# A change to a kernel

A Trainium2 kernel in raw Bass. Each change is traced through the code before it is run; then its result is given, and at the end why.

## The inputs

From the reference program:

~~~python
D_MODEL = 1024
BATCH = 1
SEQ = 1024
DEPTH = 1
HEAD_DIM = 64
H_GROUP = D_MODEL // 128
W_GROUP = H_GROUP * HEAD_DIM
N_GROUPS = 3
D_MIX = N_GROUPS * W_GROUP
D_IN = N_GROUPS * 4 * W_GROUP + H_GROUP
CHUNK = 64
N_LEFT_CHUNKS = 8
BAND = (N_LEFT_CHUNKS + 1) * CHUNK
REL_CLIP = 128
Q_BLOCK = 128
EPS = 1e-6
kernel_name = "hymba_style_sb_chunk_fox_hybrid"
_drawn_inputs = setup_inputs
def setup_inputs(seed: int = 0) -> dict:
    key = jax.random.key(seed)
    ks = jax.random.split(key, 10)
    f32 = jnp.float32
    x = jax.random.normal(ks[0], (BATCH, SEQ, D_MODEL), f32)
    norm_g = 1.0 + 0.02 * jax.random.normal(ks[1], (DEPTH, D_MODEL), f32)
    w_in = jax.random.normal(ks[2], (DEPTH, D_MODEL, D_IN), f32) * D_MODEL ** -0.5
    b_forget = 3.0 + 0.5 * jax.random.normal(ks[3], (DEPTH, H_GROUP), f32)
    q_norm_ch = 1.0 + 0.02 * jax.random.normal(ks[4], (DEPTH, HEAD_DIM), f32)
    k_norm_ch = 1.0 + 0.02 * jax.random.normal(ks[5], (DEPTH, HEAD_DIM), f32)
    q_norm_fox = 1.0 + 0.02 * jax.random.normal(ks[6], (DEPTH, HEAD_DIM), f32)
    k_norm_fox = 1.0 + 0.02 * jax.random.normal(ks[7], (DEPTH, HEAD_DIM), f32)
    rel_bias = 0.5 * jax.random.normal(ks[8], (DEPTH, H_GROUP, 2 * REL_CLIP + 1), f32)
    w_out = jax.random.normal(ks[9], (DEPTH, D_MIX, D_MODEL), f32) * D_MIX ** -0.5
    return {"x": x, "norm_g": norm_g, "w_in": w_in, "b_forget": b_forget,
            "q_norm_ch": q_norm_ch, "k_norm_ch": k_norm_ch,
            "q_norm_fox": q_norm_fox, "k_norm_fox": k_norm_fox,
            "rel_bias": rel_bias, "w_out": w_out}
def setup_inputs(seed=0):
    import zlib
    import numpy as np
    out = dict(_drawn_inputs(seed))
    spreads = {}
    factors = {'norm_g': 6.671,
     'q_norm_ch': 8.0,
     'k_norm_ch': 8.0,
     'q_norm_fox': 8.0,
     'k_norm_fox': 8.0,
     'rel_bias': 3.834}
    for name, (base, spread) in spreads.items():
        noise = np.random.default_rng([zlib.crc32(name.encode()), seed]).standard_normal(out[name].shape)
        drawn = base * np.exp(spread * noise) if base else spread * noise
        out[name] = __import__('jax').numpy.asarray(drawn.astype(out[name].dtype))
    for name, factor in factors.items():
        out[name] = (out[name] * factor).astype(out[name].dtype)
    return out
~~~

## The kernel

This version passes the check below. Parts that the changes do not touch are left out, as marked.

~~~python
from contextlib import ExitStack
import numpy as np
import concourse.bass as bass
from concourse import mybir
F32 = mybir.dt.float32
F32R = mybir.dt.float32r
ALU = mybir.AluOpType
ACT = mybir.ActivationFunctionType
AX = mybir.AxisListType
P = 128
SEQ = 1024
DM = 1024
HD = 64
HG = 8
WG = HG * HD
NGROUP = 3
# ... lines 17 to 19 left out
WIN = 5
EPS = 1e-6
BIG = 1e30
KT = DM // P
TT = SEQ // P
HALF = 512
PAIRS = 12
PPG = 4
NB = PAIRS * 16
UNITS = NB // 4
REVW = P * WIN + P
GRP = (1, 2, 0)
NORMED = 2 * PPG
NSOFT = NORMED * 16
FW = HG
QKV = 3 * P
TOKW = FW + QKV
WP = TOKW + P
# ... lines 38 to 41 left out
def ktile(j):
    return GRP[j // PPG] * PPG + j % PPG
# ... lines 44 to 53 left out
    k0, nb = window(n)
# ... lines 55 to 68 left out
def banks(u):
    first = group(4 * u)
    if u % 2 == 0:
        return [[(0, 0, 4)], [(1, 1, 3), (3, 3, 1)], [(2, 2, 2)]]
    if first == 1:
        return [[(3, 0, 4)], [(4, 0, 4)], [(2, 0, 3), (0, 0, 1)], [(5, 1, 3), (7, 3, 1)], [(1, 0, 2), (6, 2, 2)]]
    return [[(k, 0, 4)] for k in range(5)] + [[(5, 1, 3), (7, 3, 1)], [(6, 2, 2)]]
# ... lines 76 to 86 stand in the diff
def item_cost(step):
    kind = step[0]
# ... lines 89 to 94 left out
    if kind == "values":
        return sum(2 * max(109, 57.5 * c) for _, _, c in banks(step[1])[step[2]])
# ... lines 97 to 106 stand in the diff
        if at == r:
            found.append([(kind, j, *rest)])
    if j + 1 < PAIRS:
        for (kind, *rest), at in NEXT.items():
            if at == r and (kind != "sq" or j + 1 < NORMED):
                found.append([(kind, j + 1, *rest)])
    if r == 8 and j + 1 < NORMED:
        found.append([("bias", j + 1, 0)])
    if r == 0 and 0 < j < NORMED:
        found.append([("bias", j, 1)])
    if j == 0 and r in (0, 4):
# ... lines 118 to 141 stand in the diff
    for i in range(2 * FIRST_T):
        for k in range(MF):
# ... lines 144 to 168 stand in the diff
                steps += [("norm", 0, 0), ("vsplit", 0, 0, 0)]
            if i == 5:
                steps += [("bias", 0, 0), ("bias", 0, 1), ("heads", 0, 0, 0)]
            if i == 6:
                steps += [("vsplit", 0, 1, 0)]
            if i == 7:
                steps += [("sq", 0, 1)]
        else:
# ... lines 177 to 184 stand in the diff
        blocks = []
        for r in range(16):
            n = 16 * j + r
# ... lines 188 to 203 left out
            more = extras(j, r)
# ... lines 205 to 209 left out
            if n < NSOFT:
                items.append([("rescale", n)])
# ... lines 212 to 222 stand in the diff
                    more, cost, mark = fill[0]
                    if at + cost / 2 > target or (at < hold and i + 1 < len(items)):
                        break
                    fill.pop(0)
                    for s in more:
                        if s[0] != "weights":
                            steps.append(s)
                    at += cost
                    if mark:
                        hold = at + REST[mark]
# ... lines 233 to 247 stand in the diff
    for b in range(1, nb):
        seq += [("turn", last, b), ("values", last, b - 1)]
    seq.append(("values", last, nb - 1))
    k = 0
    for i, s in enumerate(seq):
        steps.append(s)
        k1 = 11 * (i + 1) // len(seq)
# ... lines 255 to 268 left out
PLAN = plan()
def turns_of(step):
    return {"x": 2, "heads": 1, "turn": 1, "forget": 1}.get(step[0], 0)
TURN0 = {}
_t = 0
# ... lines 274 to 287 stand in the diff
for _i, _s in enumerate(CHUNKS):
    _slot = _i if _i < KT else (0, 1, 8)[_i % 3]
    CSLOT.append(_slot)
# ... lines 291 to 301 stand in the diff
    return last_turn(("turn", u, len(banks(u)) - 1))
def build(nc, x, norm_g, w_in, b_forget, q_norm_ch, k_norm_ch, q_norm_fox, k_norm_fox, rel_bias, w_out, out):
    decay_d = nc.dram_tensor("decay_scratch", (HG, SEQ), F32).ap()
    rev_d = nc.dram_tensor("bias_scratch", (HG, REVW), F32).ap()
    skew_d = nc.dram_tensor("skew_scratch", (HG, P, REVW), F32).ap()
    mix_d = nc.dram_tensor("mixed_scratch", (2, DMIX, SEQ), F32).ap()
    with ExitStack() as ctx:
        def sb(name, shape, dt=F32):
            return ctx.enter_context(nc.sbuf_tensor(name, shape, dt))
        def sem(name):
            return ctx.enter_context(nc.semaphore(name))
        big = sb("big", [P, 2 * KT * SEQ + 2 * KT * WP], F32R)
        hT = [big[:, i * KT * SEQ:(i + 1) * KT * SEQ].rearrange("p (k s) -> p k s", k=KT) for i in range(2)]
# ... lines 315 to 322 stand in the diff
        piece = [raw_flat[:, i * HALF:(i + 1) * HALF] for i in range(6)]
        stack = sb("stack", [P, 2, 3, SEQ], F32R)
        vst = sb("vst", [P, 3, TT, P], F32R)
        qks = sb("qks", [P, TT, 2 * P])
        qks_flat = qks[:, :, :].rearrange("p a b -> p (a b)")
        gate = sb("gate", [P, 2, SEQ])
# ... lines 329 to 341 left out
        gcol = sb("gcol", [P, KT])
        gain = sb("gain", [P, NGROUP])
        wfr = sb("wfr", [P, KT, FW])
        bf = sb("bf", [HG, 1])
        carry = sb("carry", [HG, 1])
        psS = ctx.enter_context(nc.psum_tensor("psS", [P, 2, 2 * HALF], F32))
        psT = ctx.enter_context(nc.psum_tensor("psT", [P, 2, HALF], F32))
        psO = ctx.enter_context(nc.psum_tensor("psO", [P, HALF], F32))
        psP = ctx.enter_context(nc.psum_tensor("psP", [P, HALF], F32))
        wplace = [wraw[:, 0, :], wraw[:, 1, :]] + [raw_flat[:, i * HALF:(i + 1) * HALF] for i in range(6)] + [wraw[:, 2, :]]
# ... lines 352 to 360 left out
            (7, vst[:, :, :, :].rearrange("p a b c -> p (a b c)")))}
# ... lines 362 to 368 stand in the diff
        s_gcol = sem("s_gcol")
        s_gain = sem("s_gain")
        s_x = [sem(f"s_x{i}") for i in range(TT)]
        s_xsq = sem("s_xsq")
        s_ms = sem("s_ms")
        s_rs = sem("s_rs")
        s_xn = sem("s_xn")
        s_wld = [sem(f"s_wld{i}") for i in range(9)]
        s_whi = sem("s_whi")
        s_wlo = sem("s_wlo")
        s_wfl = sem("s_wfl")
# ... lines 380 to 382 left out
        s_turn = sem("s_turn")
# ... lines 384 to 390 stand in the diff
        s_sq = sem("s_sq")
        s_sum = sem("s_sum")
        s_ss = sem("s_ss")
        s_rn = sem("s_rn")
        s_qn = sem("s_qn")
        s_qc = sem("s_qc")
        s_vhi = sem("s_vhi")
        s_vlo = sem("s_vlo")
# ... lines 399 to 409 left out
        s_prod = sem("s_prod")
# ... lines 411 to 421 left out
        s_fl = sem("s_fl")
# ... lines 423 to 430 stand in the diff
        s_full3 = sem("s_fulllast")
# ... lines 432 to 447 left out
        def _(sp):
            def load_chunk(c):
                if c >= len(CHUNKS):
                    return
                step = CHUNKS[c]
                if step[0] == "weights":
# ... lines 454 to 461 stand in the diff
                    dst = wplace[CSLOT[c]]
                if CPRIOR[c] >= 0:
                    sp.wait_ge(s_wlo, CPRIOR[c] + 1)
                sp.dma_start(dst, src).then_inc(s_wld[CSLOT[c]], 16)
# ... lines 466 to 468 left out
            load_chunk(0)
            load_chunk(1)
            load_x(1)
            for c in range(2, KT):
# ... lines 473 to 484 stand in the diff
                    sp.dma_start(rev_d, rev_row).then_inc(s_revd, 16)
                    sp.wait_ge(s_revd, 16)
                    for hd in range(2):
                        sp.dma_start(skew_d[hd], rev_d[hd:hd + 1, :].broadcast_to([P, REVW])).then_inc(s_skew, 16)
# ... lines 489 to 491 left out
                if kind == "bias":
# ... lines 493 to 499 left out
                    if j < PPG:
                        if j == 1 and s == 0:
                            sp.wait_ge(s_skew, 16 * HG)
                        src = bass.AP(skew_d[hd].tensor, hd * P * REVW + P - 1, [[REVW - 1, P], [1, P * WIN]])
# ... lines 504 to 511 left out
                if kind == "mix":
# ... lines 513 to 516 left out
                    sp.dma_start(mix_d[0, rows, u * HALF:(u + 1) * HALF], mst[:, :]).then_inc(s_mix[u], 16)
                    sp.dma_start(mix_d[1, rows, u * HALF:(u + 1) * HALF],
# ... lines 519 to 540 stand in the diff
                            sp.dma_start(resid[t], x[0, t * P:(t + 1) * P, :]).then_inc(s_res3, 16)
# ... lines 542 to 581 left out
        def _(pool):
            nc.gpsimd.memset(ident_raw, 0.0).then_inc(s_const, 1)
            pool.wait_ge(s_const, 1)
            nc.gpsimd.affine_select(out=ident_raw, in_=ident_raw, compare_op=ALU.not_equal, fill=1.0,
                                    base=0, pattern=[[-1, P]], channel_multiplier=1).then_inc(s_const, 1)
            nc.gpsimd.memset(mhalf[:, :], -0.5).then_inc(s_const, 1)
            nc.gpsimd.memset(mask_raw, 0.0).then_inc(s_const, 1)
            pool.wait_ge(s_const, 4)
# ... lines 590 to 596 stand in the diff
                    pool.wait_ge(done[POOL_BEHIND[step][0]], POOL_BEHIND[step][1])
                if kind == "square":
                    _, t = step
                    pool.wait_ge(s_ms, t + 1)
                    nc.gpsimd.tensor_tensor(xs[:, t, 1:2], xs[:, t, 0:1], mhalf[:, 0:1], ALU.pow).then_inc(s_rs, 1)
                if kind == "sq":
                    _, j, u = step
# ... lines 604 to 609 stand in the diff
                    for s in range(2):
                        pool.wait_ge(s_turn, last_turn(("heads", j - 1, s, u)))
                    nc.gpsimd.tensor_copy(qk_out(0, u), qk_raw(0, u))
                    nc.gpsimd.tensor_copy(qk_out(1, u), qk_raw(1, u)).then_inc(s_qc, 1)
                if kind == "gather":
                    _, u = step
                    j, s, h = u // 4, u // 2 % 2, u % 2
                    rows, cols = slice(s * HD, (s + 1) * HD), slice(h * HALF, (h + 1) * HALF)
                    pool.wait_ge(s_gate, 2 * j + h + 1)
                    pool.wait_ge(s_os, u + 1)
                    nc.gpsimd.tensor_tensor(gate[rows, j % 2, cols], gate[rows, j % 2, cols], otmp[rows, :],
                                            ALU.mult).then_inc(s_prod, 1)
        @block.scalar
# ... lines 623 to 628 stand in the diff
                kind = step[0]
                if kind == "square":
                    _, t = step
                    act.wait_ge(s_x[t], 16)
                    if t:
# ... lines 634 to 641 stand in the diff
                            for g, (q, k) in enumerate(((q_norm_ch, k_norm_ch), (q_norm_fox, k_norm_fox))):
# ... lines 643 to 653 left out
                if kind == "constants":
                    act.wait_ge(s_const, 5)
                    nc.scalar.activation(mask[:, :], mask_raw, ACT.Copy).then_inc(s_identr, 1)
                if kind == "weights":
                    _, j, k = step
                    c = CHUNK[step]
# ... lines 660 to 669 stand in the diff
                if kind == "wout":
# ... lines 671 to 678 stand in the diff
                                         ACT.Copy).then_inc(s_whi, 1)
# ... lines 680 to 686 stand in the diff
                            act.wait_ge(s_vlo, VSPLIT[j - 1, s, u] + 1)
                        if j - 1 < NORMED:
                            act.wait_ge(s_qn, 2 * (j - 1) + u + 1)
                        else:
                            act.wait_ge(s_qc, 2 * (j - 1 - NORMED) + u + 1)
                        if j == 1:
                            act.wait_ge(s_turn, last_turn(("forget", u)))
# ... lines 694 to 714 stand in the diff
                    if j:
                        for s in range(2):
                            act.wait_ge(s_turn, last_turn(("heads", j - 1, s, u)))
                    nc.scalar.activation(qks[:, 4 * u:4 * u + 4, :], raw[:, 4 * u:4 * u + 4, FW:FW + 2 * P],
                                         ACT.Square).then_inc(s_sq, 1)
                if kind == "heads":
# ... lines 721 to 723 left out
                    cols = slice(u * HALF, (u + 1) * HALF)
# ... lines 725 to 729 left out
                    nc.scalar.activation(stack[0:HD, s, 0, cols], psT[0:HD, m % 2, :], ACT.Copy,
                                         scale=gain[0:HD, g:g + 1])
# ... lines 732 to 809 left out
        def _(dve):
            for step in PLAN:
# ... lines 812 to 832 left out
                if kind == "x":
                    _, t = step
                    for u in range(2):
# ... lines 836 to 838 left out
                        nc.vector.tensor_tensor(hT[1][:, ks, q], psT[:, m % 2, :].rearrange("p (k q) -> p k q", k=4),
                                                hT[0][:, ks, q].bitcast(F32), ALU.subtract).then_inc(s_evac, 1)
                if kind == "weights":
# ... lines 842 to 854 stand in the diff
                                            ALU.subtract).then_inc(s_wf, 1)
                if kind == "wout":
                    c = CHUNK[step]
                    pos, half = wout_at(step[1])
                    dve.wait_ge(s_whi, c + 1)
                    cols = slice(half * HALF, (half + 1) * HALF)
                    nc.vector.tensor_tensor(wo[1][:, pos, cols], wplace[CSLOT[c]], wo[0][:, pos, cols].bitcast(F32),
                                            ALU.subtract).then_inc(s_wlo, 1)
                if kind == "gate":
# ... lines 864 to 871 stand in the diff
                    half = ms[:, 16 * u:16 * u + 16]
                    dve.wait_ge(s_sq, i + 1)
                    nc.vector.tensor_reduce(half, qks[:, 4 * u:4 * u + 4, :].rearrange("p t (f c) -> p (t f) c", f=4),
                                            AX.X, ALU.add).then_inc(s_sum, 1)
                    dve.wait_ge(s_sum, i + 1)
                    nc.vector.tensor_scalar(half, half, 1.0 / HD, EPS, ALU.mult, ALU.add).then_inc(s_ss, 1)
                if kind == "norm" and step[1] < NORMED:
# ... lines 879 to 882 left out
                    for f in range(2):
                        ins = nc.vector.tensor_tensor(qk_out(f, u), qk_raw(f, u),
# ... lines 885 to 983 left out
                if kind == "mix":
                    _, j, u = step
                    half = gate[:, j % 2, u * HALF:(u + 1) * HALF]
                    dve.wait_ge(s_mhi, 2 * j + u + 1)
# ... lines 988 to 1002 stand in the diff
                        dve.wait_ge(s_res5, 48)
                    nc.vector.tensor_tensor(end_tile(t, c), endbank[g % 5], end_tile(t, c), ALU.add).then_inc(s_sum_out, 1)
        @block.tensor
        def _(pe):
            pe.wait_ge(s_identr, 1)
            for step in PLAN:
                kind = step[0]
                if kind == "x":
                    _, t = step
                    pe.wait_ge(s_xn, t + 1)
                    for u in range(2):
# ... lines 1014 to 1016 left out
                        for i in range(4):
                            ins = nc.tensor.transpose(psT[:, m % 2, i * P:(i + 1) * P],
                                                      xt[t][:, (4 * u + i) * P:(4 * u + i + 1) * P], ident)
# ... lines 1020 to 1030 stand in the diff
                            pe.wait_ge(s_gate, 2 * jb + ib + 1)
                    if k0 == 0 and j == 0:
                        pe.wait_ge(s_evac, last_turn(("x", i if what == "t" else 4 * i + 3)))
                    if j == 0 and gi == 0 and k0 == 0:
# ... lines 1035 to 1054 stand in the diff
                    m = TURN0[step]
                    if j < NORMED:
# ... lines 1057 to 1060 left out
                    for i in range(4):
                        ins = nc.tensor.transpose(psT[:, m % 2, i * P:(i + 1) * P],
# ... lines 1063 to 1098 left out
                if kind == "turn":
# ... lines 1100 to 1107 left out
                    col = 0
                    for kb, q0, cnt in banks(u)[b]:
                        for q in range(q0, q0 + cnt):
                            n = 4 * u + q
                            at = z_at(n)[0] + (kb - window(n)[0]) * P
                            ins = nc.tensor.transpose(psT[:, m % 2, col:col + P], z[:, at:at + P], ident)
                            col += P
                    ins.then_inc(s_turn, 1)
                if kind == "values":
# ... lines 1117 to 1120 left out
                    if b == 0:
                        for half in range(h + 1):
# ... lines 1123 to 1128 stand in the diff
                    for pi, (kb, q0, cnt) in enumerate(pieces):
                        for v in range(2):
                            ins = nc.tensor.matmul(psO[:, q0 * P:(q0 + cnt) * P], vst[:, (2 * j + s) % 3, kb, :],
                                                   pt[:, ci % PTR, v, col:col + cnt * P], start=(b == 0 and v == 0),
                                                   stop=(b == nb - 1 and v == 1 and pi == len(pieces) - 1))
                        col += cnt * P
# ... lines 1135 to 1152 stand in the diff
                if kind == "end":
                    _, g, k0, k1 = step
                    t, c = ENDS[g]
                    k00 = MF if t < FIRST_T else 0
                    if k0 == 0:
# ... lines 1158 to 1164 left out
                        if t < FIRST_T:
                            pe.wait_ge(s_tail, 32 * FIRST_T)
                        elif t > 3:
                            pe.wait_ge(s_full[t], 32)
                    if k1 == PAIRS and t == 3:
# ... lines 1170 to 1176 stand in the diff
                                                   start=(k == k00 and q == 0), stop=(k == PAIRS - 1 and q == 2))
                    if k1 == PAIRS:
                        ins.then_inc(s_oacc, 1)
_INS = ["x", "norm_g", "w_in", "b_forget", "q_norm_ch", "k_norm_ch", "q_norm_fox", "k_norm_fox", "rel_bias", "w_out"]
# ... lines 1181 to 1195 left out
~~~

## The check

Each version is built for the chip and then run in the instruction-level simulator with its race detector on. The run must end, and the outputs must be finite and agree with the reference within bounds. A version can fail by a data race, a semaphore race, a deadlock, NaN or inf, wrong values, a read of memory that it has not written, or a refusal by the build. The simulator fills memory that was never written with NaN and refuses most reads of bytes that still belong to an earlier tile.

## Change 1, to the kernel above

~~~diff
--- before.py
+++ after.py
@@ -76,11 +76,11 @@
 VAL0 = [0]
 for _u in range(UNITS):
     VAL0.append(VAL0[-1] + len(banks(_u)))
-def token_order(j):
-    t, g = [("t", i) for i in range(TT)], [("g", i) for i in range(2)]
-    return t + g if j == 0 else t[:4] + g[:1] + t[4:] + g[1:]
+GROUPS = [("t", i) for i in range(TT)] + [("g", i) for i in range(2)]
+NG = len(GROUPS)
 MF = 8
 FIRST_T = 3
+EARLY = 18
 ENDS = [(3, 0), (3, 1)] + [(t, c) for t in range(FIRST_T) for c in range(2)] + [
     (t, c) for t in range(4, TT) for c in range(2)]
 NS = {"step": 230, "narrow": 178, "turn": 109}
@@ -97,10 +97,10 @@
     if kind == "heads":
         return 4 * 109
     return 0
-OWN = {("vsplit", 0, 1): 0, ("vsplit", 1, 1): 0, ("heads", 1, 0): 0, ("heads", 0, 1): 1, ("heads", 1, 1): 4}
-NEXT = {("sq", 0): 7, ("norm", 0): 8, ("heads", 0, 0): 9, ("vsplit", 0, 0): 9, ("vsplit", 1, 0): 13, ("sq", 1): 14,
-        ("norm", 1): 15}
-REST = {"t": 700, "g": 1500, "f": 900}
+OWN = {("heads", 0, 1): 0, ("heads", 1, 0): 4, ("vsplit", 0, 1): 5, ("vsplit", 1, 1): 6, ("heads", 1, 1): 8}
+NEXT = {("sq", 0): 7, ("norm", 0): 8, ("heads", 0, 0): 12, ("sq", 1): 13, ("vsplit", 0, 0): 14, ("norm", 1): 14,
+        ("vsplit", 1, 0): 15}
+REST = {"t": 1000, "g": 1800, "f": 1100}
 def extras(j, r):
     found = []
     for (kind, *rest), at in OWN.items():
@@ -118,24 +118,28 @@
         found.append([("forget", r // 4)])
     if j == 0 and 1 <= r <= 6:
         found.append([("skew", r + 1)])
+    if 1 <= r <= 2 and j + 1 < PAIRS:
+        found.append([("gatew", j + 1, r - 1)])
     if j == PAIRS - 1:
-        if r == 1:
-            found.append([("residual", 0)])
-        if r == 5:
-            found.append([("residual", 1)])
+        if r in (1, 7):
+            found.append([("residual", r // 7)])
+        if r == 9:
+            found.append([("residual", 2)])
+        if r == 0:
+            found += [[("mixF", t)] for t in range(FIRST_T)]
         if r == 9:
             found.append([("full", 3, 0)])
     return found
 def filler(j):
     if j + 1 < PAIRS:
         out = []
-        for gi, (kind, i) in enumerate(token_order(j + 1)):
+        for gi, (kind, i) in enumerate(GROUPS):
             for k in range(KT):
                 steps = [("project", j + 1, gi, k, k + 1)]
                 if k == KT - 1:
                     steps.append(("raw", j + 1, i) if kind == "t" else ("gate", j + 1, i))
-                if kind == "g" and i == 1 and j + 2 < PAIRS:
-                    steps.append(("weights", j + 2, k))
+                if kind == "g" and k % 2 and j + 2 < PAIRS:
+                    steps.append(("weights", j + 2, (KT * i + k) // 2))
                 out.append((steps, 3 * (NS["narrow"] if kind == "t" else NS["step"]), kind if k == KT - 1 else ""))
         return out
     out = []
@@ -144,25 +148,22 @@
             steps = [("first", i, k, k + 1)]
             if k == MF - 1:
                 steps.append(("part", i))
-                if i % 2 and i // 2 + 2 < FIRST_T:
-                    steps.append(("mixF", i // 2 + 2))
             out.append((steps, 3 * NS["step"], "f" if k == MF - 1 else ""))
     return out
 def plan():
-    steps = [("square", 0), ("scale", 0), ("x", 0), ("weights", 0, 0), ("weights", 0, 1), ("square", 1),
-             ("weights", 0, 2), ("weights", 0, 3), ("scale", 1), ("x", 1), ("weights", 0, 4), ("weights", 0, 5),
-             ("square", 2), ("weights", 0, 6), ("weights", 0, 7), ("wf",), ("scale", 2)]
-    order = token_order(0)
-    for gi, (kind, i) in enumerate(order):
+    steps = [("square", 0), ("scale", 0), ("weights", 0, 0), ("weights", 0, 1), ("square", 1), ("wf",), ("x", 0), ("scale", 1),
+             ("weights", 0, 2), ("weights", 0, 3), ("x", 1), ("weights", 0, 4), ("weights", 0, 5), ("square", 2),
+             ("scale", 2), ("weights", 0, 6), ("weights", 0, 7)]
+    for gi, (kind, i) in enumerate(GROUPS):
         steps.append(("project", 0, gi, 0, KT))
         if kind == "t":
             if i + 2 < TT:
                 steps.append(("x", i + 2))
-            steps.append(("raw", 0, i))
             if i + 3 < TT:
                 steps += [("square", i + 3), ("scale", i + 3)]
+            steps.append(("raw", 0, i))
             if i == 1:
-                steps.append(("constants",))
+                steps += [("constants",), ("gatew", 0, 0), ("gatew", 0, 1)]
             if i == 3:
                 steps += [("rev",), ("sq", 0, 0)]
             if i == 4:
@@ -177,8 +178,7 @@
             steps.append(("gate", 0, i))
             if i == 0:
                 steps.append(("norm", 0, 1))
-            else:
-                steps += [("weights", 1, k) for k in range(KT)]
+            steps += [("weights", 1, k) for k in range(4 * i, 4 * i + 4)]
     late = {}
     for j in range(PAIRS):
         fill = filler(j)
@@ -212,11 +212,13 @@
             blocks.append(items)
         total = sum(item_cost(s) for items in blocks for it in items for s in it) + sum(c for _, c, _ in fill)
         each = total / 16
-        start = 0.0 if j + 1 < PAIRS else 2.5
+        start = 0.0 if j + 1 < PAIRS else 3.0
         at = hold = 0.0
         for r, items in enumerate(blocks):
             for i, it in enumerate(items):
                 steps += it
+                if j + 1 == PAIRS and i in (1, 3) and 2 * r + i // 2 < EARLY:
+                    steps.append(("wout", 2 * r + i // 2))
                 at += sum(item_cost(s) for s in it)
                 target = (r + (i + 1) / len(items)) * each
                 while fill and r + (i + 1) / len(items) > start:
@@ -233,15 +235,11 @@
                     late.setdefault(j, []).extend(s for s in more if s[0] == "weights")
                 for s in late.pop(j, []):
                     steps.append(s)
-            if j + 1 == PAIRS:
-                steps += [("wout", c) for c in range(4 * r, min(4 * r + 4, 20))]
         for more, _, _ in fill:
             steps += more
-        if j + 2 == PAIRS:
-            steps += [("mixF", 0), ("mixF", 1)]
     last = UNITS - 1
     steps += [("gather", last - 1), ("mix", PAIRS - 1, 0), ("tail", 0)]
-    steps += [("wout", c) for c in range(20, 24)]
+    steps += [("wout", c) for c in range(EARLY, 24)]
     steps += [("end", 0, 0, 11)]
     seq = [("turn", last, 0)]
     nb = len(banks(last))
@@ -274,14 +272,14 @@
 for _s in PLAN:
     TURN0[_s] = _t
     _t += turns_of(_s)
-POOL_KIND = [s for s in PLAN if s[0] in ("square", "sq", "gather") or (s[0] == "norm" and s[1] >= NORMED)]
+POOL_KIND = [s for s in PLAN if s[0] in ("square", "sq", "gather", "gatew") or (s[0] == "norm" and s[1] >= NORMED)]
 POOL_BEHIND = {}
-_n = {"square": 0, "sq": 0, "gather": 0, "norm": 0}
+_n = {"square": 0, "sq": 0, "gather": 0, "norm": 0, "gatew": 0}
 for _i, _s in enumerate(POOL_KIND):
     POOL_BEHIND[_s] = (POOL_KIND[_i - 1][0], _n[POOL_KIND[_i - 1][0]]) if _i else ("const", 6)
     _n[_s[0]] += 1
 VSPLIT = {s[1:]: i for i, s in enumerate(s for s in PLAN if s[0] == "vsplit")}
-CHUNKS = [s for s in PLAN if s[0] in ("weights", "wout")]
+CHUNKS = [s for s in PLAN if s[0] in ("weights", "gatew", "wout")]
 CHUNK = {s: i for i, s in enumerate(CHUNKS)}
 CSLOT, CUSE, CPRIOR = [], [], []
 _last = {}
@@ -291,11 +289,10 @@
     CPRIOR.append(_last.get(_slot, (-1, 0))[0])
     CUSE.append(_last.get(_slot, (-1, 0))[1] + 1)
     _last[_slot] = (_i, CUSE[-1])
-CORDER = {t: t[1] if t[0] == "wout" else None for t in CHUNKS}
 def wout_at(c):
-    if c < 16:
-        return c % 8, c // 8
-    return 8 + (c - 16) // 2, c % 2
+    if c < 2 * MF:
+        return c % MF, c // MF
+    return MF + (c - 2 * MF) // 2, c % 2
 def last_turn(step):
     return TURN0[step] + turns_of(step)
 def unit_turned(u):
@@ -315,8 +312,7 @@
         w0 = 2 * KT * SEQ
         wpair = [big[:, w0 + i * KT * WP:w0 + (i + 1) * KT * WP].rearrange("p (k c) -> p k c", k=KT) for i in range(2)]
         wo = [big[:, i * 12 * DM:(i + 1) * 12 * DM].rearrange("p (k c) -> p k c", k=12) for i in range(2)]
-        mixF = [big[:, (12 * i + 10) * DM:(12 * i + 12) * DM].rearrange("p (h k q) -> p h k q", h=2, k=MF)
-                for i in range(2)]
+        mixF = [[wo[h][:, 9 + t, :].rearrange("p (k q) -> p k q", k=MF) for h in range(2)] for t in range(FIRST_T)]
         wraw = sb("wraw", [P, WR, HALF])
         raw = sb("raw", [P, TT, TOKW])
         raw_flat = raw[:, :, :].rearrange("p a b -> p (a b)")
@@ -362,7 +358,8 @@
         lastT = [stack[:, 1, t, :].rearrange("p (h k q) -> p h k q", h=2, k=4) for t in range(FIRST_T)]
         resid = {3: qks_flat[:, 0:DM], 4: qks_flat[:, DM:2 * DM], 5: z[:, 0:DM], 6: z[:, DM:2 * DM], 7: z[:, 2 * DM:3 * DM]}
         def end_tile(t, c):
-            return piece[2 * t + c] if t < FIRST_T else resid[t][:, c * HALF:(c + 1) * HALF]
+            return piece[FIRST_T * c + t] if t < FIRST_T else resid[t][:, c * HALF:(c + 1) * HALF]
+        bank0 = [psP, psO]
         endbank = [psP[:, :]] + [psS[:, i // 2, i % 2 * HALF:(i % 2 + 1) * HALF] for i in range(4)]
         s_const = sem("s_const")
         s_identr = sem("s_identr")
@@ -384,7 +381,9 @@
         s_hi = sem("s_hi")
         s_evac = sem("s_evac")
         s_proj = sem("s_proj")
-        s_wk = sem("s_wk")
+        s_tk = sem("s_tk")
+        s_gk = sem("s_gk")
+        s_gmul = sem("s_gmul")
         s_raw = sem("s_raw")
         s_ge = sem("s_ge")
         s_gate = sem("s_gate")
@@ -423,8 +422,8 @@
         s_fa = sem("s_fa")
         s_fc = sem("s_fc")
         s_fdma = sem("s_fdma")
-        s_mixF = [sem("s_mixF0"), sem("s_mixF1")]
-        s_res = sem("s_res")
+        s_mixF = [sem(f"s_mixF{t}") for t in range(FIRST_T)]
+        s_res = [sem("s_res0"), sem("s_res1")]
         s_first = sem("s_first")
         s_half = sem("s_half")
         s_full = {t: sem(f"s_full{t}") for t in range(3, TT)}
@@ -454,8 +453,14 @@
                     _, j, k = step
                     g, jj = divmod(ktile(j), PPG)
                     src = w_in[0, k * P:(k + 1) * P, g * 4 * WG:(g + 1) * 4 * WG].rearrange(
-                        "p (f c) -> p f c", f=4)[:, :, jj * P:(jj + 1) * P]
-                    dst = wplace[CSLOT[c]].rearrange("p (f c) -> p f c", f=4)
+                        "p (f c) -> p f c", f=4)[:, 0:3, jj * P:(jj + 1) * P]
+                    dst = wplace[CSLOT[c]][:, 0:QKV].rearrange("p (f c) -> p f c", f=3)
+                elif step[0] == "gatew":
+                    _, j, h = step
+                    g, jj = divmod(ktile(j), PPG)
+                    col = (g * 4 + 3) * WG + jj * P
+                    src = w_in[0, h * HALF:(h + 1) * HALF, col:col + P].rearrange("(k p) c -> p k c", p=P)
+                    dst = wplace[CSLOT[c]].rearrange("p (k c) -> p k c", k=4)
                 else:
                     pos, half = wout_at(step[1])
                     src = w_out[0, ktile(pos) * P:(ktile(pos) + 1) * P, half * HALF:(half + 1) * HALF]
@@ -473,12 +478,13 @@
                 load_chunk(c)
             for t in range(2, TT):
                 load_x(t)
-            load_chunk(KT)
+            for c in range(KT, KT + 3):
+                load_chunk(c)
             for step in PLAN:
                 kind = step[0]
-                if kind in ("weights", "wout"):
+                if kind in ("weights", "gatew", "wout"):
                     c = CHUNK[step]
-                    if c >= KT - 2:
+                    if c >= KT:
                         load_chunk(c + 3)
                 if kind == "rev":
                     sp.wait_ge(s_rev, 1)
@@ -519,22 +525,22 @@
                                  gate[:, j % 2, u * HALF:(u + 1) * HALF]).then_inc(s_mix[u], 16)
                 if kind == "mixF":
                     _, t = step
-                    if t < 2:
-                        sp.wait_ge(s_wk, KT * PAIRS)
+                    if t == 0:
+                        sp.wait_ge(s_gk, KT * PAIRS)
                         sp.wait_ge(s_mix[0], 32 * MF)
-                    else:
-                        sp.wait_ge(s_first, 2 * (t - 1))
                     for h in range(2):
-                        sp.dma_start(mixF[t % 2][:, h, :, :].bitcast(F32),
+                        sp.dma_start(mixF[t][h].bitcast(F32),
                                      mix_d[h, 0:MF * P, t * P:(t + 1) * P].rearrange("(k p) q -> p k q", p=P)
-                                     ).then_inc(s_mixF[t % 2], 16)
+                                     ).then_inc(s_mixF[t], 16)
                 if kind == "residual":
-                    if step[1] == 0:
-                        sp.wait_ge(s_vlo, len(VSPLIT))
-                        sp.wait_ge(s_qc, 2 * (PAIRS - NORMED))
-                        for i in range(2 * FIRST_T):
-                            t, c = divmod(i, 2)
-                            sp.dma_start(piece[i], x[0, t * P:(t + 1) * P, c * HALF:(c + 1) * HALF]).then_inc(s_res, 16)
+                    c = step[1]
+                    if c < 2:
+                        for s in range(2):
+                            sp.wait_ge(s_vlo, VSPLIT[PAIRS - 1, s, c] + 1)
+                        sp.wait_ge(s_qc, 2 * (PAIRS - 1 - NORMED) + c + 1)
+                        for t in range(FIRST_T):
+                            sp.dma_start(piece[FIRST_T * c + t], x[0, t * P:(t + 1) * P, c * HALF:(c + 1) * HALF]
+                                         ).then_inc(s_res[c], 16)
                     else:
                         sp.wait_ge(s_turn, last_turn(("heads", PAIRS - 1, 1, 1)))
                         for t in (3, 4):
@@ -590,7 +596,7 @@
             nc.gpsimd.affine_select(out=mask_raw, in_=mask_raw, compare_op=ALU.is_gt, fill=BIG,
                                     base=129, pattern=[[-1, 386]], channel_multiplier=1).then_inc(s_const, 1)
             nc.gpsimd.memset(rb[:, :, SEQ:SEQ + 1], 1.0).then_inc(s_const, 1)
-            done = {"const": s_const, "square": s_rs, "sq": s_rn, "gather": s_prod, "norm": s_qc}
+            done = {"const": s_const, "square": s_rs, "sq": s_rn, "gather": s_prod, "norm": s_qc, "gatew": s_gmul}
             for step in PLAN:
                 kind = step[0]
                 if step in POOL_BEHIND:
@@ -604,6 +610,15 @@
                     pool.wait_ge(s_ss, 2 * j + u + 1)
                     nc.gpsimd.tensor_tensor(rs[:, 16 * u:16 * u + 16], ms[:, 16 * u:16 * u + 16], mhalf[:, 0:16],
                                             ALU.pow).then_inc(s_rn, 1)
+                if kind == "gatew":
+                    _, j, h = step
+                    c = CHUNK[step]
+                    w = wplace[CSLOT[c]].rearrange("p (k c) -> p k c", k=4)
+                    pool.wait_ge(s_wld[CSLOT[c]], 16 * CUSE[c])
+                    if c < KT + 2:
+                        pool.wait_ge(s_gcol, 16)
+                    nc.gpsimd.tensor_tensor(w, w, gcol[:, 4 * h:4 * h + 4].rearrange("p (k a) -> p k a", a=1).broadcast_to(
+                        [P, 4, P]), ALU.mult).then_inc(s_gmul, 1)
                 if kind == "norm" and step[1] >= NORMED:
                     _, j, u = step
                     pool.wait_ge(s_raw, TT * j + 4 * u + 4)
@@ -623,6 +638,8 @@
         def _(act):
             with nc.allow_non_contiguous_dma(reason="the gains, once"):
                 nc.scalar.dma_start(gcol[:, :], norm_g.rearrange("a (k p) -> p (a k)", p=P)).then_inc(s_gcol, 16)
+            nc.scalar.dma_start(wfr[:, :, :], w_in[0, :, NGROUP * 4 * WG:].rearrange("(k p) c -> p k c", p=P)
+                                ).then_inc(s_wfl, 16)
             act.wait_ge(s_const, 2)
             nc.scalar.activation(identr[:, :], ident_raw, ACT.Copy).then_inc(s_identr, 1)
             for step in PLAN:
@@ -634,8 +651,6 @@
                         act.wait_ge(s_xsq, t)
                     nc.scalar.activation(rb[:, 1, 0:SEQ], xt[t], ACT.Square, accum_out=xs[:, t, 0:1]).then_inc(s_xsq, 1)
                     if t == 0:
-                        nc.scalar.dma_start(wfr[:, :, :], w_in[0, :, NGROUP * 4 * WG:].rearrange("(k p) c -> p k c", p=P)
-                                            ).then_inc(s_wfl, 16)
                         act.wait_ge(s_identr, 1)
                         nc.scalar.dma_start(rel_row, rel_bias[0, :, 1:RELW]).then_inc(s_rel, 16)
                         with nc.allow_non_contiguous_dma(reason="the gains, once"):
@@ -660,10 +675,18 @@
                     if c == 0:
                         act.wait_ge(s_gcol, 16)
                     if j:
-                        act.wait_ge(s_wk, KT * (j - 1) + k + 1)
+                        act.wait_ge(s_tk, KT * (j - 1) + k + 1)
                     act.wait_ge(s_wld[CSLOT[c]], 16 * CUSE[c])
-                    nc.scalar.activation(wpair[0][:, k, FW:WP], wplace[CSLOT[c]], ACT.Copy,
+                    nc.scalar.activation(wpair[0][:, k, FW:TOKW], wplace[CSLOT[c]][:, 0:QKV], ACT.Copy,
                                          scale=gcol[:, k:k + 1]).then_inc(s_whi, 1)
+                if kind == "gatew":
+                    _, j, h = step
+                    c = CHUNK[step]
+                    if j:
+                        act.wait_ge(s_gk, KT * (j - 1) + 4 * h + 4)
+                    act.wait_ge(s_gmul, 2 * j + h + 1)
+                    nc.scalar.activation(wpair[0][:, 4 * h:4 * h + 4, TOKW:WP],
+                                         wplace[CSLOT[c]].rearrange("p (k c) -> p k c", k=4), ACT.Copy).then_inc(s_whi, 1)
                 if kind == "wf":
                     act.wait_ge(s_wfg, 1)
                     nc.scalar.activation(wpair[0][:, :, 0:FW], wfr[:, :, :], ACT.Copy).then_inc(s_wfh, 1)
@@ -671,8 +694,8 @@
                     c = CHUNK[step]
                     pos, half = wout_at(step[1])
                     if step[1] == 0:
-                        act.wait_ge(s_wk, KT * PAIRS)
-                    if step[1] == 20:
+                        act.wait_ge(s_gk, KT * PAIRS)
+                    if step[1] == EARLY:
                         act.wait_ge(s_first, 2 * FIRST_T)
                     act.wait_ge(s_wld[CSLOT[c]], 16 * CUSE[c])
                     nc.scalar.activation(wo[0][:, pos, half * HALF:(half + 1) * HALF], wplace[CSLOT[c]],
@@ -680,7 +703,10 @@
                 if kind == "raw":
                     _, j, t = step
                     u = t // 4
-                    act.wait_ge(s_proj, 9 * j + token_order(j).index(("t", t)) + 1)
+                    if t < TT - 1:
+                        act.wait_ge(s_proj, TT * j + t + 1)
+                    else:
+                        act.wait_ge(s_tk, KT * (j + 1))
                     if j and t % 4 == 0:
                         for s in range(2):
                             act.wait_ge(s_vhi, VSPLIT[j - 1, s, u] + 1)
@@ -694,21 +720,21 @@
                     if j:
                         nc.scalar.activation(raw[:, t, FW:TOKW], psP[:, 0:QKV], ACT.Copy).then_inc(s_raw, 1)
                     else:
-                        nc.scalar.activation(raw[:, t, :], psP[:, 0:TOKW], ACT.Copy).then_inc(s_raw, 1)
+                        nc.scalar.activation(raw[:, t, :], bank0[t % 2][:, 0:TOKW], ACT.Copy).then_inc(s_raw, 1)
                 if kind == "gate":
                     _, j, u = step
                     if u == 0:
-                        act.wait_ge(s_proj, 9 * j + token_order(j).index(("g", 0)) + 1)
+                        act.wait_ge(s_proj, TT * (j + 1))
                     else:
-                        act.wait_ge(s_wk, KT * (j + 1))
+                        act.wait_ge(s_gk, KT * (j + 1))
                     if j >= 2:
                         act.wait_ge(s_mix[u], 32 * (j - 1))
                     elif j == 0:
                         act.wait_ge(s_turn, last_turn(("x", 3)))
                     else:
                         act.wait_ge(s_turn, last_turn(("x", 3)))
-                    nc.scalar.activation(gate[:, j % 2, u * HALF:(u + 1) * HALF], psP[:, :], ACT.Tanh,
-                                         scale=0.5).then_inc(s_ge, 1)
+                    nc.scalar.activation(gate[:, j % 2, u * HALF:(u + 1) * HALF], (bank0[u] if j == 0 else psP)[:, :],
+                                         ACT.Tanh, scale=0.5).then_inc(s_ge, 1)
                 if kind == "sq":
                     _, j, u = step
                     act.wait_ge(s_raw, TT * j + 4 * u + 4)
@@ -842,13 +868,21 @@
                     _, j, k = step
                     c = CHUNK[step]
                     dve.wait_ge(s_whi, c + 1)
-                    nc.vector.scalar_tensor_tensor(out=wpair[1][:, k, FW:WP], in0=wplace[CSLOT[c]], scalar=gcol[:, k:k + 1],
-                                                   in1=wpair[0][:, k, FW:WP].bitcast(F32), op0=ALU.mult,
-                                                   op1=ALU.subtract).then_inc(s_wlo, 1)
-                    if c == 0:
+                    nc.vector.scalar_tensor_tensor(out=wpair[1][:, k, FW:TOKW], in0=wplace[CSLOT[c]][:, 0:QKV],
+                                                   scalar=gcol[:, k:k + 1], in1=wpair[0][:, k, FW:TOKW].bitcast(F32),
+                                                   op0=ALU.mult, op1=ALU.subtract).then_inc(s_wlo, 1)
+                    if c == 1:
                         dve.wait_ge(s_wfl, 16)
                         nc.vector.tensor_tensor(wfr[:, :, :], wfr[:, :, :], gcol[:, :].rearrange("p (k a) -> p k a", a=1
                                                 ).broadcast_to([P, KT, FW]), ALU.mult).then_inc(s_wfg, 1)
+                if kind == "gatew":
+                    _, j, h = step
+                    c = CHUNK[step]
+                    dve.wait_ge(s_whi, c + 1)
+                    cols = wpair[1][:, 4 * h:4 * h + 4, TOKW:WP]
+                    nc.vector.tensor_tensor(cols, wplace[CSLOT[c]].rearrange("p (k c) -> p k c", k=4),
+                                            wpair[0][:, 4 * h:4 * h + 4, TOKW:WP].bitcast(F32),
+                                            ALU.subtract).then_inc(s_wlo, 1)
                 if kind == "wf":
                     dve.wait_ge(s_wfh, 1)
                     nc.vector.tensor_tensor(wpair[1][:, :, 0:FW], wfr[:, :, :], wpair[0][:, :, 0:FW].bitcast(F32),
@@ -864,8 +898,8 @@
                     _, j, u = step
                     half = gate[:, j % 2, u * HALF:(u + 1) * HALF]
                     dve.wait_ge(s_ge, 2 * j + u + 1)
-                    nc.vector.scalar_tensor_tensor(out=half, in0=half, scalar=1.0, in1=psP[:, :], op0=ALU.add,
-                                                   op1=ALU.mult).then_inc(s_gate, 1)
+                    nc.vector.scalar_tensor_tensor(out=half, in0=half, scalar=1.0,
+                                                   in1=(bank0[u] if j == 0 else psP)[:, :], op0=ALU.add, op1=ALU.mult).then_inc(s_gate, 1)
                 if kind == "sq":
                     _, j, u = step
                     i = 2 * j + u
@@ -988,15 +1022,16 @@
                     nc.vector.tensor_tensor(half.bitcast(F32R), half, mst[:, :], ALU.subtract).then_inc(s_mlo, 1)
                 if kind == "part":
                     i = step[1]
+                    c, t = divmod(i, FIRST_T)
                     dve.wait_ge(s_first, i + 1)
-                    dve.wait_ge(s_res, 16 * 2 * FIRST_T)
+                    dve.wait_ge(s_res[c], 16 * FIRST_T)
                     nc.vector.tensor_tensor(piece[i], psP[:, :], piece[i], ALU.add).then_inc(s_half, 1)
                 if kind == "result":
                     g = step[1]
                     t, c = ENDS[g]
                     dve.wait_ge(s_oacc, g + 1)
                     if t < FIRST_T:
-                        dve.wait_ge(s_half, 2 * t + c + 1)
+                        dve.wait_ge(s_half, FIRST_T * c + t + 1)
                     if t == 3:
                         dve.wait_ge(s_res3, 32)
                     if t == 5:
@@ -1020,11 +1055,12 @@
                         ins.then_inc(s_turn, 1)
                 if kind == "project":
                     _, j, gi, k0, k1 = step
-                    order = token_order(j)
-                    what, i = order[gi]
-                    if k0 == 0 and 10 * j + gi:
-                        jb, gb = divmod(10 * j + gi - 1, 10)
-                        kb, ib = token_order(jb)[gb]
+                    what, i = GROUPS[gi]
+                    dst = bank0[gi % 2] if j == 0 else psP
+                    before = NG * j + gi - (2 if j == 0 else 1)
+                    if k0 == 0 and before >= 0:
+                        jb, gb = divmod(before, NG)
+                        kb, ib = GROUPS[gb]
                         if kb == "t":
                             pe.wait_ge(s_raw, TT * jb + ib + 1)
                         else:
@@ -1035,20 +1071,24 @@
                         pe.wait_ge(s_wf, 1)
                     for k in range(k0, k1):
                         if gi == 0:
-                            pe.wait_ge(s_wlo, KT * j + k + 1)
+                            pe.wait_ge(s_wlo, CHUNK["weights", j, k] + 1)
+                        if gi == TT and k % 4 == 0:
+                            pe.wait_ge(s_wlo, CHUNK["gatew", j, k // 4] + 1)
                         for q, (a, b) in enumerate(((0, 0), (0, 1), (1, 0))):
                             if what == "t":
                                 first = 0 if j == 0 else FW
-                                ins = nc.tensor.matmul(psP[:, 0:TOKW - first], hT[a][:, k, i * P:(i + 1) * P],
+                                ins = nc.tensor.matmul(dst[:, 0:TOKW - first], hT[a][:, k, i * P:(i + 1) * P],
                                                        wpair[b][:, k, first:TOKW],
                                                        start=(k == 0 and q == 0), stop=(k == KT - 1 and q == 2))
                             else:
-                                ins = nc.tensor.matmul(psP[:, :], wpair[b][:, k, TOKW:WP],
+                                ins = nc.tensor.matmul(dst[:, :], wpair[b][:, k, TOKW:WP],
                                                        hT[a][:, k, i * HALF:(i + 1) * HALF],
                                                        start=(k == 0 and q == 0), stop=(k == KT - 1 and q == 2))
-                        if gi == 9:
-                            ins.then_inc(s_wk, 1)
-                    if k1 == KT and gi < 9:
+                        if gi == TT - 1:
+                            ins.then_inc(s_tk, 1)
+                        if gi == NG - 1:
+                            ins.then_inc(s_gk, 1)
+                    if k1 == KT and gi not in (TT - 1, NG - 1):
                         ins.then_inc(s_proj, 1)
                 if kind == "heads":
                     _, j, s, u = step
@@ -1123,6 +1163,8 @@
                             pe.wait_ge(s_vlo, VSPLIT[j, s, half] + 1)
                         if u:
                             pe.wait_ge(s_os, u)
+                        else:
+                            pe.wait_ge(s_gate, 2)
                     pe.wait_ge(s_evac, last_turn(("turn", u, b)))
                     col = 0
                     pieces = banks(u)[b]
@@ -1135,18 +1177,18 @@
                     ins.then_inc(s_pv, 1)
                 if kind == "first":
                     _, i, k0, k1 = step
-                    t, c = divmod(i, 2)
+                    c, t = divmod(i, FIRST_T)
                     if k0 == 0:
-                        pe.wait_ge(s_mixF[t % 2], 32 * (t // 2 + 1))
+                        pe.wait_ge(s_mixF[t], 32)
                         if i == 0:
                             pe.wait_ge(s_gate, 2 * PAIRS)
                         else:
                             pe.wait_ge(s_half, i)
                     for k in range(k0, k1):
                         if t == 0:
-                            pe.wait_ge(s_wlo, PAIRS * KT + 8 * c + k + 1)
+                            pe.wait_ge(s_wlo, CHUNK["wout", MF * c + k] + 1)
                         for q, (a, b) in enumerate(((0, 0), (0, 1), (1, 0))):
-                            ins = nc.tensor.matmul(psP[:, :], mixF[t % 2][:, a, k, :], wo[b][:, k, c * HALF:(c + 1) * HALF],
+                            ins = nc.tensor.matmul(psP[:, :], mixF[t][a][:, k, :], wo[b][:, k, c * HALF:(c + 1) * HALF],
                                                    start=(k == 0 and q == 0), stop=(k == MF - 1 and q == 2))
                     if k1 == MF:
                         ins.then_inc(s_first, 1)
@@ -1170,7 +1212,7 @@
                         pe.wait_ge(s_full3, 32)
                     for k in range(max(k0, k00), k1):
                         if g < 4:
-                            pe.wait_ge(s_wlo, PAIRS * KT + (8 * c + k if k < MF else 16 + 2 * (k - MF) + c) + 1)
+                            pe.wait_ge(s_wlo, CHUNK["wout", MF * c + k if k < MF else 2 * k + c] + 1)
                         src = lastT[t][:, :, k - MF, :] if t < FIRST_T else fullT[t][:, :, k, :]
                         for q, (a, b) in enumerate(((0, 0), (0, 1), (1, 0))):
                             ins = nc.tensor.matmul(endbank[g % 5], src[:, a, :], wo[b][:, k, c * HALF:(c + 1) * HALF],
~~~

### Trace

1. The diff, in order.
 - `token_order` becomes `GROUPS` (8 token groups, then 2 gate groups), `NG`=10, `EARLY`=18.
 - `OWN`, `NEXT` and `REST` are retimed; `extras` gains gatew, a third residual step, and mixF at r=0 of pair 11.
 - `filler` and `plan` get a new order of weights, `start` 3.0, and two wouts per r instead of four at the end of r.
 - Pool gets a gatew multiply, and CHUNKS includes gatew.
 - `mixF` moves into `wo` rows 9 to 11; pieces are indexed 3c+t.
 - `bank0` = psP/psO for pair 0.
 - `s_wk` is split into `s_tk`/`s_gk`; `s_gmul`, `s_mixF[3]` and `s_res[2]` are new.
 - The wfr load moves ahead; waits on `s_wlo` go by CHUNK.

2. Chunk slots. Chunks 0..7 are the weights of pair 0; 8 and 9 are gatew(0,0) and (0,1), in slots 8 and 0; 10 is weights(1,0) in slot 1. The preamble loads 8, 9, 10; the last two wait `s_wlo` 1 and 2. At step c≥8 the load of c+3 lands in c's slot and waits `s_wlo` c+1. ACT and DVE both go in PLAN order, so `s_whi` and `s_wlo` count chunks exactly. One load is in flight per slot.

3. gatew. Pool waits `s_wld`, multiplies in SBUF (legal, no PSUM operand) and raises `s_gmul`. ACT waits `s_gmul` 2j+h+1 and `s_gk` 8(j-1)+4h+4; DVE waits `s_whi`. `gcol` is covered by `c < KT + 2` for the first two, and Pool has then seen it. Middle trip j=5, h=1: `s_gk` ≥ 40, the last k of pair 4's g1. Closed.

4. Projection counts. `s_proj` rises at gi 0..6 and 8, which is 8 per pair. raw t<7 waits 8j+t+1; raw 7 waits `s_tk` 8(j+1); gate 0 waits 8(j+1); gate 1 waits `s_gk`. All agree.

5. Two banks in pair 0. gi=2 has before=0, so raw(0); gi=9 has before=7, so raw(7), the last reader of psO. Pair 1, gi=0 has before=9 and waits `s_gate` 2, which covers both gates. The first values into psO wait `s_gate` 2. The engines stay bank-separated.

6. The raw area against the pieces. A token takes 392 words. Pieces 0..2 cover 0..1536, inside tokens 0..3 (0..1568); residual(0) waits for the u=0 splits and `s_qc` 7. Piece 3 begins in token 3, whose splits precede the u=1 ones. `s_res[c]` reaches 48. Closed.

7. mixF in wo rows. Early wouts 0..17 fill rows 0..8 only; mixF holds rows 9, 10, 11 of both halves. The load waits `s_gk` 96, so hT and wpair are dead. wout 18 waits `s_first` 6 before row 9 is overwritten. `s_mix[0]` 256 is the same threshold as before; pairs 0..7 supply the rows. No overlap.

8. Does pair 11 place each wout before the step that needs it? `if j + 1 == PAIRS and i in (1, 3)` puts wout 2r at item 1 and 2r+1 at item 3. So wout 0,1 are at r=0, 2,3 at r=1, 4,5 at r=2, and 6,7 at r=3 items 1 and 3. A block with fewer than four items would lose a wout; the item lists are left out.

9. Where does the filler put `first(0, k)`? The loop opens when `r + (i + 1) / len(items) > start` with start 3.0. That holds at r=3, i=0, since 3+1/len > 3. The filler has 6·8=48 entries of 3·230=690, in all 33120, so 2070 of `each` is filler. Nothing has been inserted before r=3, so `at` is short of `target` by about 3·2070=6210 plus each/len, plus or minus unevenness in the pair's own work. Entries go in while at+345 ≤ target. Eight entries need about 7·690+345=5175. `hold` is 0 until the eighth, and each pop adds only 690.

10. Could own work at the front use the deficit up? Some item costs are left out. The printed costs (109 per transpose, 57.5 per tile twice for values) suggest about 1800 per block of own work. If the turns and values of the previous odd unit all fell in r 0..2, own work there would be some 7300 against an average 5400. The deficit is then about 4800, which still inserts k=0..6 at i=0, and k=7 follows at i=1 or 2, because `target` grows by each/len per item. To escape, the unseen costs must be front-loaded considerably more.

11. Follow that order. PLAN holds r=3 item 0, `first(0,0..7)`, `part(0)`, item 1, wout 6, items 2 and 3, wout 7. PE at k=6 runs `pe.wait_ge(s_wlo, CHUNK["wout", MF * c + k] + 1)`. DVE walks PLAN in order and meets `part` first: `dve.wait_ge(s_first, i + 1)`, i=0. `s_first` rises only after k=7 (`if k1 == MF`). wout 6 and 7 raise `s_wlo` on DVE after that part step. PE waits for DVE and DVE for PE, with nothing else to free either. Even in the milder case, with k=7 inserted at item 2, part(0) still precedes wout 7 on DVE.

12. Did the old order avoid it? Four wouts at the end of each r put 0..7 before the end of r=1, with start at 2.5. The halved rate moved 6 and 7 into r=3 while start moved only to 3.0. Later groups: first(3) needs wout 8..15, which stand by r=7, and it is reached near r=8. No trouble there.

13. The remaining places. `first` uses c,t=divmod(i,3), `part` the same, and `result` waits 3c+t+1; consistent. Filler weights: (8i+k)//2 for odd k gives 0..7, after the gi=7 group that raises `s_tk`. wfg at c==1 precedes wf on ACT and DVE with no cycle.

14. Weighing. Semaphore counts, slots, banks and aliasing close. The one open fault is the order of first(0,6..7) and part(0) against wout 6 and 7 in pair 11; it depends on partly hidden costs, but the printed ones point to a circular wait between PE and DVE. The forecast is a deadlock, with a pass as the alternative if the hidden costs keep the eighth entry behind wout 7.

Verdict before the run: it deadlocks (chance of passing: 35 in 100).

### Result

The version deadlocked.

~~~text
DeadlockException: Deadlock detected!
simulate(): machine quiescent with 34 timeline(s) still parked — deadlock:
  core 0 I-12726: parked on SemWait { wait: SyncWait { sync_type: semaphore, id: 126, ant_name: Some("s_wlo"), wait_mode: sem_ge_imm, wait_value: Some(127), wait_reg: None }, receive_overhead_ns: 29 }
  core 0 I-3607: parked on SemWait { wait: SyncWait { sync_type: semaphore, id: 157, ant_name: Some("s_pv"), wait_mode: sem_ge_imm, wait_value: Some(202), wait_reg: None }, receive_overhead_ns: 4 }
  core 0 I-445: parked on SemWait { wait: SyncWait { sync_type: semaphore, id: 126, ant_name: Some("s_wlo"), wait_mode: sem_ge_imm, w
~~~

## Trying a fix

Step 11 found it. `s_wlo` 127 is `CHUNK["wout", 6] + 1`: twelve pairs give 120 chunks, so PE's `first(0, 6)` is parked before wout 6 in PLAN. The `s_pv` waiter likely follows; the third line is cut. Start 3.0 is too early for two wouts per block.

~~~diff
--- before.py
+++ after.py
@@ -213,5 +213,5 @@
         total = sum(item_cost(s) for items in blocks for it in items for s in it) + sum(c for _, c, _ in fill)
         each = total / 16
-        start = 0.0 if j + 1 < PAIRS else 3.0
+        start = 0.0 if j + 1 < PAIRS else 4.0
         at = hold = 0.0
         for r, items in enumerate(blocks):
~~~

With 4.0 the filler opens at r=4, item 0, after wout 0 to 7, so neither `first(0, k)` nor `part(0)` precedes a wout it depends on. `first(3, k)` starts at the 25th entry, near r=8 on average, while wout 8 to 15 end at r=7. The remaining risk is uneven hidden cost, or a race that the early stop hid in the new piece, `mixF` or end layout. Chance of passing: 77 in 100.

The patched version passed the check.

The pass confirms that keeping the filler shut until r=4 removes the cycle; the patched version was not run on a chip. It cures the fault and gives up the filler's chance to run in r=3, `first(0, 0..5)` included, although their wouts already stood earlier. That `first(3, k)` stays behind wouts 8 to 15 still rests on pacing and left-out costs; a dependency test in the filler loop of `plan` would fix that order.

## Why change 1 failed

The rule comes from the code: engines walk PLAN in order and wait on semaphores, so a producer step has to stand in PLAN before any step whose wait blocks one of the producer's engines on the consumer or on work queued behind it. Before the change, four wouts per round, `start` at 2.5 and the pacing kept that order; no explicit test did. The Trainium skill's hang page, "Debugging Trainium Hangs", names unsatisfiable waits as a cause, so a chip would hang too (not run).

The trace in hindsight. Step 11 decided it, with the placement of step 8 and the opening of step 9. Steps 8 to 10 rested on left-out lines, the item lists and some item costs. The first result settles that doubt: the hidden costs do not keep `first(0, 6)` behind wout 6. No printed line of the message shows DVE parked at `part(0)`; that half of the cycle is read from the code. The pass of the patched version bears out, in the simulator only, the closed checks on slots, banks and the `mixF` rows.

To carry over. When a change thins out or delays producer steps in a paced instruction plan, compare for each filler entry the position of the last producer it waits for with that of the first step at which any engine that runs the producer waits for the entry or for work queued behind it.
